# A change to a kernel

A Trainium2 kernel in raw Bass. Each change is traced through the code before it is run; then its result is given, and at the end why.

## The inputs

From the reference program:

~~~python
D_MODEL = 1024
BATCH = 1
SEQ = 256
DEPTH = 2
N_MIXERS = 2
HEAD_DIM = 64
ROPE_THETA = 10000.0
NORM_EPS = 1e-6
NSA_HEADS = 16
NSA_KV_HEADS = 4
CMP_LEN = 32
CMP_STRIDE = 16
CMP_HIDDEN = 256
SLC_LEN = 64
SLC_TOPK = 16
WIN_LEN = 512
FORCE_BONUS = 1e4
SLC_Q_CHUNK = 16
NSA_IN_DIM = NSA_HEADS * HEAD_DIM + 6 * NSA_KV_HEADS * HEAD_DIM + 3 * NSA_HEADS
SWA_HEADS = 16
SWA_KV_HEADS = 2
SWA_WINDOW = 128
SWA_IN_DIM = SWA_HEADS * HEAD_DIM + 2 * SWA_KV_HEADS * HEAD_DIM
Q_BLOCK = 128
D_FF = 2816
CONV_WIDTH = 3
N_A = (DEPTH + 1) // 2
N_B = DEPTH // 2
DEPTH_2 = 1
CHUNK = 64
N_META = 16
SB_HEADS = 8
SB_HEAD_DIM = 64
GLA_HEADS = 4
GLA_HEAD_DK = 128
GLA_HEAD_DV = 256
GATE_RANK = 16
GATE_TAU = 16.0
CONV_W = 3
N_BRANCHES = 2
EPS = 1e-6
SB_WIDTH = SB_HEADS * SB_HEAD_DIM
GLA_K_WIDTH = GLA_HEADS * GLA_HEAD_DK
GLA_V_WIDTH = GLA_HEADS * GLA_HEAD_DV
IN_TOTAL = 3 * SB_WIDTH + 2 * GLA_K_WIDTH + 2 * GLA_V_WIDTH + GATE_RANK + N_BRANCHES * D_MODEL
def setup_inputs(seed=0):
    out = dict(first_inputs(seed))
    for name, value in second_inputs(seed + 1).items():
        if name != "x":
            out[name + "_2"] = value
    return out
def setup_inputs(seed=0):
    import zlib
    import numpy as np
    out = dict(_drawn_inputs(seed))
    spreads = {}
    factors = {'nsa_cmp_pe': 4.558,
     'norm_mix': 3.288,
     'gla_head_norm_2': 5.003,
     'norm_mix_post_2': 3.481,
     'norm_ffn_pre_2': 3.195,
     'conv_b_2': 5.111,
     'norm_ffn_post_2': 17.368,
     'swa_b_o': 3.485}
    for name, (base, spread) in spreads.items():
        noise = np.random.default_rng([zlib.crc32(name.encode()), seed]).standard_normal(out[name].shape)
        drawn = base * np.exp(spread * noise) if base else spread * noise
        out[name] = __import__('jax').numpy.asarray(drawn.astype(out[name].dtype))
    for name, factor in factors.items():
        out[name] = (out[name] * factor).astype(out[name].dtype)
    return out
~~~

## The kernel

This version passes the check below. Parts that the changes do not touch are left out, as marked.

~~~python
import concourse.bass as bass
from concourse import mybir
from contextlib import ExitStack
import numpy as np
F32 = mybir.dt.float32
F32R = mybir.dt.float32r
BF16 = mybir.dt.bfloat16
U16 = mybir.dt.uint16
ALU = mybir.AluOpType
ACT = mybir.ActivationFunctionType
AX = mybir.AxisListType
D, SEQ, META = 1024, 256, 16
SLAB = 2048
T1, T2 = SEQ, SEQ + META
KC = D // 128
# ... lines 16 to 24 left out
LEAD = META - 2
# ... lines 26 to 40 left out
    def put(a, cols, name, v):
        a[:, cols[name][0]:cols[name][1]] = v
# ... lines 43 to 74 left out
    def put(table, c, vector):
        v = np.asarray(vector, np.float32).reshape(-1, 128).T
        tab[:, table, c:c + v.shape[1]] = v
# ... lines 78 to 94 left out
def build(nc, A, out):
    ctx = ExitStack()
    with ctx:
# ... lines 98 to 112 left out
        ones = sb("ones", [128, 128])[:, :]
# ... lines 114 to 125 left out
        h2 = sb("h2", [128, KC, T2])
        xh, xl = sb("xh", [128, KC, T2], F32R), sb("xl", [128, KC, T2], F32R)
        sq = sb("sq", [128, 4, T2])
        rstd = sb("rstd", [128, T2])
        root = sb("root", [128, T2])
        eps_col = sb("eps_col", [128, 8])
# ... lines 132 to 140 left out
        AT_PLACE = 33
# ... lines 142 to 168 left out
        bank = [psum[:, 512 * i:512 * i + 512] for i in range(8)]
# ... lines 170 to 172 left out
        first_sq = [sq[:, c, 0:T1] if c < 4 else big[:, (AT_PLACE + 2 * KC + c - 4) * T1:(AT_PLACE + 2 * KC + c - 3) * T1] for c in range(KC)]
# ... lines 174 to 225 left out
        post_gain = big[:, 52 * T2 - D:52 * T2]
        y_gained = xT[:, :, :].rearrange("p c t -> p (c t)")[:, 0:2 * D].rearrange("p (b n) -> p b n", b=2)
# ... lines 228 to 237 left out
        proj_done, proj_taken, down_part = map(sem, ("proj_done", "proj_taken", "down_part"))
        xh_even, xh_odd, xl_ready, sq_ready, ss_step, ss_moved, ss_total, root_ready = map(sem, (
            "xh_even", "xh_odd", "xl_ready", "sq_ready", "ss_step", "ss_moved", "ss_total", "root_ready"))
# ... lines 241 to 261 left out
        h2_even, h2_odd, normed = map(sem, ("h2_even", "h2_odd", "normed"))
# ... lines 263 to 294 left out
        def plain(w, c0, c1, k=KC):
            slab(k, c1 - c0, [(lambda v: v, rows(w)[:, :, c0:c1])], max(1, (c1 - c0) // 128))
# ... lines 297 to 311 left out
        for c0 in (1024, 1280, 0, 256, 512, 768):
            plain(w_in, c0, c0 + 256)
        plain(w_in, 2560, 2608)
        for c0 in (1536, 2048, 1792, 2304):
            plain(w_in, c0, c0 + 256)
        for c0 in range(0, 1024, 256):
            plain(A["nsa_w_o"][0], c0, c0 + 256)
        gu = A["ffn_w_gu"]
        ffn_at = [updown(gu[0][:, 0:DFF], gu[0][:, DFF:2 * DFF], A["ffn_w_down"][0])]
        M_SWA = len(split_at)
        w_qkv = A["swa_w_qkv"][0]
        for c0 in (1024, 0, 256, 512, 768):
            plain(w_qkv, c0, c0 + 256)
        for c0 in range(0, 1024, 256):
            plain(A["swa_w_o"][0], c0, c0 + 256)
        ffn_at.append(updown(gu[1][:, 0:DFF], gu[1][:, DFF:2 * DFF], A["ffn_w_down"][1]))
        M_IN2 = len(split_at)
        w2_in = A["w_in_2"][0]
        for c0 in range(0, 3584, 256):
            plain(w2_in, c0, c0 + 256)
        plain(w2_in, 4608, 4624)
        for c0 in range(3584, 4608, 256):
            plain(w2_in, c0, c0 + 256)
        for c0 in range(4624, 6672, 256):
            plain(w2_in, c0, c0 + 256)
        M_SBO = len(split_at)
        for c0 in (0, 512):
            plain(A["w_sb_out_2"][0], c0, c0 + 512, k=4)
        M_GLO = len(split_at)
        for w in (A["w_gla_out_2"][0], A["w_o_2"][0]):
            for c0 in range(0, 1024, 256):
                plain(w, c0, c0 + 256)
        ffn_at.append(updown(A["w_ffn_up_2"][0], A["w_ffn_gate_2"][0], A["w_ffn_down_2"][0], done=2))
        ups = [(gu[0][:, 0:DFF], gu[0][:, DFF:2 * DFF]), (gu[1][:, 0:DFF], gu[1][:, DFF:2 * DFF]),
               (A["w_ffn_up_2"][0], A["w_ffn_gate_2"][0])]
        def hidden(v, T):
            return v[:, :, :].rearrange("p f t -> p (f t)")[:, 0:FC * T].rearrange("p (f t) -> p f t", t=T)
        N_NSA = 0
        N_NSA_O = 21
        N_FFN = [29, 29 + 52 + 10 + 8, 0]
        N_SWA = N_FFN[0] + 52
        N_SWA_O = N_SWA + 10
        N_IN2 = N_FFN[1] + 52
        N_SBO = N_IN2 + 36 + 1 + 16
        N_GLO = N_SBO + 8
        N_WO2 = N_GLO + 8
# ... lines 358 to 364 stand in the diff
            def put(self, ins, signal=None):
                s = self.own if signal is None else signal
                self.count[id(s)] = self.count.get(id(s), 0) + 1
                ins.then_inc(s, 1)
                self.last = (s, self.count[id(s)])
            def skip(self, signal, n):
                self.count[id(signal)] = self.count.get(id(signal), 0) + n
                self.last = (signal, self.count[id(signal)])
            def settle(self):
                self.eng.wait_ge(*self.last)
        act_step, dve_step, pool_step = sem("act_step"), sem("dve_step"), sem("pool_step")
        def each(ap, n, axis=1):
            v = ap.unsqueeze(axis)
            return v.broadcast_to([*v.shape[:axis], n, *v.shape[axis + 1:]])
        NSA = [(8, 1), (9, 1), (10, 0), (11, 0)] + [(i, 1) for i in range(8)] + [(16, 0), ("k", 0), ("k", 2), ("k", 4), ("k", 6),
               (12, 0), (13, 0), (14, 0), (15, 0)]
        SWA = [("k", 0), (9, 0)] + [(i, 1) for i in range(8)]
        TOP = LEVELS + 2
        def later(v, b):
            return v.rearrange("p (q h b) -> p q h b", h=2, b=b)[:, :, 1, :]
        def is_roped(entry):
            return entry[0] == "k" or entry[1] == 1
        STREAMS = {0: 0, 1: 1, 2: 2, 3: 3, 5: 4, 7: 5}
        NSA_ROPED, SWA_ROPED = 14, 9
        V_SWA = 24
        def nsa_part(p):
            return p // 3, p % 3
        def nsa_copied(p):
            ci, kind = nsa_part(p)
            return (at_pt_act, ci + 1) if kind == 2 else (at_pt, 2 * ci + kind + 1)
        def blocks_of(v):
            return v[:, 0:SW].rearrange("p (b k) -> p b k", b=3)[:, :, 0:128]
        def swa_copied(ci, a):
            return (at_pt_act, 8 + ci + 1) if a else (at_pt, 16 + ci + 1)
        def out_bank(ci, nsa):
            return 2 + ci % 2 if nsa else ci % 2
        def bank_of(n):
            for l in range(3):
# ... lines 403 to 430 left out
        def _(sp):
# ... lines 432 to 436 left out
            def issue_ffn(l):
# ... lines 438 to 441 left out
                if l == 2:
                    sp.wait_ge(mix_full, 8)
                    sp.dma_start(post_gain, A["norm_ffn_post_2"][0].unsqueeze(0).broadcast_to([128, D])).then_inc(post_loaded, 16)
# ... lines 445 to 480 left out
            for tb, c0, c1, count in ((0, 0, D, 2), (1, 0, 512, 3), (1, 512, D, 4)):
                sp.wait_ge(y_taken, count)
                sp.dma_start(out[0][128 * tb:128 * tb + 128, c0:c1], o_sb[:, tb, c0:c1]).then_inc(out_stored, 16)
            sp.wait_ge(out_stored, 16 * 3)
        @block.tensor
        def _(pe):
# ... lines 487 to 512 left out
                          source[0][:, :, t0:T], True).then_inc(proj_done, 1)
                line["n"] += 1
            def chunk_pair(parts, T, ready=None, t0=0):
                n = line["n"]
                pe.wait_ge(proj_taken, max(bank_free(n), bank_free(n + 1)))
                for k in range(KC):
                    if ready is not None:
                        pe.wait_ge(ready[0], ready[1] + k + 1)
                    for c in range(2):
                        high_terms(bank[bank_of(n + c)][:, t0:T], parts, k, slice(128 * c, 128 * c + 128), xh[:, k, t0:T],
                                   xl[:, k, t0:T], k == 0)
                pe.wait_ge(w_lo, parts[2] + 1)
                for c in range(2):
                    low_terms(bank[bank_of(n + c)][:, t0:T], parts, [(k, k) for k in range(KC)], slice(128 * c, 128 * c + 128),
                              xh[:, :, t0:T], True).then_inc(proj_done, 1)
                line["n"] += 2
            def out_opening(m0, ready, k0, k1):
                n, parts = line["n"], (view(w_h, m0 % 2, KC, 256), None)
                if k0 == 0:
                    pe.wait_ge(w_hi, m0 + 1)
                for k in range(k0, k1):
                    pe.wait_ge(ready[0], ready[1] + k + 1)
                    for c in range(2):
                        high_terms(bank[bank_of(n + c)][:, 0:T1], parts, k, slice(128 * c, 128 * c + 128), at_h[:, k, :], at_l[:, k, :],
                                   k == 0)
            def out_closing(m0):
                n, parts = line["n"], (None, view(w_l, m0 % 2, KC, 256))
                pe.wait_ge(w_lo, m0 + 1)
                for c in range(2):
                    low_terms(bank[bank_of(n + c)][:, 0:T1], parts, [(k, k) for k in range(KC)], slice(128 * c, 128 * c + 128),
                              at_h, True).then_inc(proj_done, 1)
                line["n"] += 2
            def turn(ins, signal):
                for dst, src in ins:
                    k = src.shape[0]
                    last = nc.tensor.transpose(dst, src, ident[0:k, 0:k])
                last.then_inc(signal, 1)
            def sum_squares(i, T, c0, c1, t0=0):
# ... lines 551 to 564 stand in the diff
                if l == 1:
                    pe.wait_ge(sq_sum, 3)
                    mm(bank[7][:, T1:2 * T1], ones, sqb[:, 0, 0:T1], start=False, stop=False, skip_group_check=True)\
                        .then_inc(ss_step, 1)
            def sum_rest(l):
                for c in range(4, 8):
                    pe.wait_ge(sq_rest, 4 * l + c - 3)
                    mm(bank[7][:, 0:T1], ones, sq[:, c % 4, 0:T1], start=False, stop=c == 7, skip_group_check=True).then_inc(ss_step, 1)
                    if l == 1:
                        pe.wait_ge(sqb_rest, c - 3)
                        mm(bank[7][:, T1:2 * T1], ones, sqb[:, c % 4, 0:T1], start=False, stop=c == 7, skip_group_check=True)\
                            .then_inc(ss_step, 1)
            def opening(m, T, l, stream, t0=0):
                n = line["n"]
                k_wide = sizes[split_at[m]]
                parts = view(w_h, m % 2, *k_wide), view(w_l, m % 2, *k_wide), m
                pe.wait_ge(proj_taken, max(bank_free(n), bank_free(n + 1)))
                for half in range(2):
                    if half:
                        if l == 0:
                            sum_rest(l)
                        pe.wait_ge(w_hi, m + 1)
                    else:
                        pe.wait_ge(half_hi, l + 1)
                    for c in range(2):
                        for k in range(4 * half, 4 * half + 4):
                            if c == 0:
                                pe.wait_ge(xl_ready, 8 * stream + k + 1)
                            high_terms(bank[bank_of(n + c)][:, t0:T], parts, k, slice(128 * c, 128 * c + 128), xh[:, k, t0:T],
                                       xl[:, k, t0:T], k == 0)
                    if half:
                        pe.wait_ge(w_lo, m + 1)
                    else:
                        pe.wait_ge(half_lo, l + 1)
                    for c in range(2):
                        last = low_terms(bank[bank_of(n + c)][:, t0:T], parts, [(k, k) for k in range(4 * half, 4 * half + 4)],
                                         slice(128 * c, 128 * c + 128), xh[:, :, t0:T], half == 1)
                        if half:
# ... lines 603 to 606 left out
            def first_opening():
                parts = view(w_h, 0, KC, 256), view(w_l, 0, KC, 256)
                for half in range(2):
# ... lines 610 to 619 left out
                    if half:
                        group_sums(0, 0)
                        group_sums(0, 4)
# ... lines 623 to 718 left out
            for _ in range(20):
                mm(bank[6][:, 0:128], ones, ones, start=True, stop=True, skip_group_check=True)
# ... lines 721 to 723 left out
            for n in range(2, 21):
# ... lines 725 to 727 left out
                chunk(parts, 0 if n == 12 else n % 2 if n < 12 else (n - 13) % 2, KC, 48 if n == 12 else 128, T1,
                      beside={2: (4, lambda: group_total(0)), 20: (5, second_opening)}.get(n))
                if n == 5:
                    pe.wait_ge(meta_sqsum, 1)
                    mm(bank[6][:, 0:META], ones, meta_rstd[:, :], start=True, stop=True).then_inc(meta_ss, 1)
# ... lines 733 to 838 left out
            def out_proj(m0, ready, T, norm, K=KC, source=(xh, xl), t0=0, between=None):
                for c in range(8):
# ... lines 841 to 846 left out
                        out_closing(m0)
                    elif norm not in (1, 3, 6) or c > 1:
                        chunk(parts, c % (16 // K), K, 128, T, ready if c == 0 else None, source, t0)
                    if norm == 6 and c >= 2:
                        sum_squares(norm, T, c - 2, c - 1, t0)
                    if norm in GROUPED and c == 4:
                        group_sums(norm, 0)
                    if between is not None and c == 1:
                        between()
                if norm == 6:
                    sum_squares(norm, T, 6, 8, t0)
            def h_turn(c):
                for tb in range(2):
                    last = nc.tensor.transpose(bank[H_BANK[tb, c // 4]][:, 128 * (c % 4):128 * (c % 4) + 128],
                                               h2[:, c, META + 128 * tb:META + 128 * tb + 128], ident)
                    if c % 4 == 3:
                        last.then_inc(h_turned, 1)
            m7 = ffn_at[2][1]
            SPANS = [(LEAD, T2), (META, T2)]
            def half_of(f, q):
                a, b = SPANS[q]
                return bank[2 * f + q][:, a:b], slice(128 * q, 128 * q + 128), slice(a, b)
            def block_terms(k):
                pe.wait_ge(xh_odd if k % 2 else xh_even, 4 * STREAMS[7] + k // 2 + 1)
                if k == 0:
                    pe.wait_ge(w_lo, m7 + 1)
                for w in (w_h, w_l):
                    for q in range(2):
                        dst, cols, at = half_of(0, q)
                        mm(dst, view(w, m7 % 2, KC, 256)[:, k, cols], xh[:, k, at], start=k == 0 and w is w_h, stop=False)
            def first_slabs():
                def terms(f, q, w, x, first=False, last=False):
                    dst, cols, at = half_of(f, q)
                    for k in range(KC):
                        if x is xl and f == 0:
                            pe.wait_ge(xl_ready, 8 * STREAMS[7] + k + 1)
                        ins = mm(dst, view(w, (m7 + f) % 2, KC, 256)[:, k, cols], x[:, k, at], start=first and k == 0,
                                 stop=last and k == KC - 1)
# ... lines 885 to 890 stand in the diff
                    terms(0, q, w_h, xl, last=True).then_inc(proj_done, 1)
                for q in range(2):
                    terms(1, q, w_h, xl)
                pe.wait_ge(w_lo, m7 + 2)
                for q in range(2):
                    terms(1, q, w_l, xh, last=True).then_inc(proj_done, 1)
            def down_tokens():
                m0, hh, hl = ffn_at[2][1] + FC, hidden(hid_h, T1), hidden(hid_l, T1)
                def high(g, tb, ks, parts):
                    for k in range(*ks):
                        for x in (hh, hl):
                            mm(bank[y_bank(g, tb)], x[:, k, 128 * tb:128 * tb + 128], parts[0][:, k - ks[0], :],
                               start=k == 0 and x is hh, stop=False)
                def low(g, tb, ks, parts):
                    for k in range(*ks):
                        last = mm(bank[y_bank(g, tb)], hh[:, k, 128 * tb:128 * tb + 128], parts[1][:, k - ks[0], :],
                                  start=False, stop=k == FC - 1)
                    return last
                for g in range(2):
                    for part, ks in enumerate(DOWN_PARTS[0:6 if g == 0 else 4]):
                        parts = split(m0 + 6 * g + part)
                        if g == 0:
                            pe.wait_ge(hidden_ready, 2 * FC + ks[1])
                        for tb in range(2):
                            high(g, tb, ks, parts)
                        pe.wait_ge(w_lo, parts[2] + 1)
                        for tb in range(2):
                            last = low(g, tb, ks, parts)
                            if ks[1] == FC:
                                last.then_inc(proj_done, 1)
                        if ks[1] < FC:
                            last.then_inc(down_part, 1)
                for tb in range(2):
                    for part in (4, 5):
                        ks = DOWN_PARTS[part]
                        parts = split(m0 + 6 + part)
                        high(1, tb, ks, parts)
                        if tb == 0:
# ... lines 929 to 931 left out
            def ffn(l, norm, t0, t1, T=T1):
# ... lines 933 to 936 left out
                def first_up(i):
                    parts = view(w_h, m0 % 2, KC, 256), view(w_l, m0 % 2, KC, 256), m0
                    pe.wait_ge(w_hi, m0 + 1)
                    for k in range(KC):
                        if k == KC - 1:
                            group_sums(i, 4)
# ... lines 943 to 947 left out
                    for q in range(2):
                        if q:
                            group_total(i)
# ... lines 951 to 1032 left out
            def project2(c0, c1):
                for c in range(c0, c1):
# ... lines 1035 to 1147 left out
                    if lv < 2:
                        pe.wait_ge(vt_taken, 7 + 5 + lv)
                    for n in range(GN):
                        last = mm(bank[6 + lv % 2][0:16, 16 * n:16 * n + 16], k[:, n, 256:T2], q[:, n, 256:T2],
                                  start=True, stop=True, skip_group_check=True)
                last.then_inc(g_att, 1)
            level(0)
            for lv in range(1, TOP + 1):
                if lv > 1:
                    project2(31 + 2 * lv, 33 + 2 * lv)
                level(lv)
            project2(51, 52)
            pe.wait_ge(g_sel, TOP + 1)
            for o in range(8):
                n, dv = o // 2, o % 2
                b = bank[2 + o % 4]
                if o >= 4:
                    pe.wait_ge(go_taken, o - 3)
                cols = slice(256 * n + 128 * dv, 256 * n + 128 * dv + 128)
                mm(b[:, LEAD:T2], gv_tok[:, 0, cols], att0[:, n, LEAD:T2], start=True, stop=True, skip_group_check=True)
                mm(b[:, 128:T2], gv_tok[:, 1, cols], att1[:, n, :], start=False, stop=True, skip_group_check=True)
                mm(b[:, 256:T2], gv_tok[0:16, 2, cols], att2[0:16, n, :], start=False, stop=True, skip_group_check=True)\
                    .then_inc(go_done, 1)
            project2(52, 53)
            for n in range(GN):
                for dv in range(2):
                    pe.wait_ge(go_sq, 2 * n + dv + 1)
                    mm(bank[6][32 * n:32 * n + 32, LEAD:T2], ones[:, 0:32], (g_tmp if n >= 2 else sq)[:, (2 * n + dv) % 4, LEAD:T2],
                       start=dv == 0, stop=dv == 1, skip_group_check=True).then_inc(go_ss, 1)
            def spread():
                pe.wait_ge(go_inverse, 1)
                pe.wait_ge(go_taken, 8)
                for n in range(GN):
                    mm(bank[2 + n][:, LEAD:T2], ones[32 * n:32 * n + 1, 0:128], go_rs[32 * n:32 * n + 1, LEAD:T2],
                       start=True, stop=True).then_inc(go_spread, 1)
            out_proj(M_SBO, (z_out, 0), T2, None, K=4, source=(z_h, z_lo), t0=LEAD, between=spread)
            out_proj(M_GLO, (go_ready, 0), T2, None, source=(go_h, go_l), t0=LEAD)
            out_proj(M_GLO + 4, (mix_ready, 0), T2, 6, t0=LEAD)
# ... lines 1186 to 1196 stand in the diff
        def _(act):
            line = Line(act, act_step)
            fn = nc.scalar.activation
            def high(m):
                n = split_at[m]
                act.wait_ge(raw_loaded[n % 2], loaded[n])
                if m >= 2:
                    act.wait_ge(*used[m - 2])
                size = sizes[n][0] * sizes[n][1]
                fn(w_h[:, m % 2, 0:size], raw[:, n % 2, 0:size], ACT.Copy).then_inc(w_hi, 1)
            def high_halves(m):
                n = split_at[m]
                act.wait_ge(raw_loaded[n % 2], loaded[n])
                act.wait_ge(*used[m - 2])
                half = sizes[n][0] * sizes[n][1] // 2
                for at, signal in ((slice(0, half), half_hi), (slice(half, 2 * half), w_hi)):
                    fn(w_h[:, m % 2, at], raw[:, n % 2, at], ACT.Copy).then_inc(signal, 1)
            act.dma_start(vecs[:, 0, :], A["gain_c"]).then_inc(gain_loaded, 16)
            act.wait_ge(prepared, 1)
            fn(scrap[:, :], eps_col[:, 0:1], ACT.Sqrt)
            def high_piece(m, j):
                n = split_at[m]
                if j == 0:
                    act.wait_ge(raw_loaded[n % 2], loaded[n])
                    act.wait_ge(*used[m - 2])
                at = slice(512 * j, 512 * j + 512)
                fn(w_h[:, m % 2, at], raw[:, n % 2, at], ACT.Copy).then_inc(w_hi if j == 3 else piece_hi, 1)
            rope = {"k": 0}
            def preload_root():
                fn(scrap[:, :], eps_col[:, 0:1], ACT.Sqrt)
            def squares(i, T, src, ready, after=None, t0=0):
                for c in range(8):
                    if c == 0 and i:
                        preload_root()
                    act.wait_ge(*ready(c))
                    if c >= 4 and i:
                        act.wait_ge(ss_step, SS_AT[i] + c - 3)
                    moved = c % 2 and i in STREAMS and i > 0
                    if moved and c < 7:
                        line.put(fn(xh[:, c, t0:T], src[:, c, t0:T], ACT.Copy, scale=vec("g", 8 * i + c)), xh_odd)
                    line.put(fn(sq[:, c % 4, t0:T] if i else first_sq[c], src[:, c, t0:T], ACT.Square), sq_ready)
                    if moved and c == 7:
                        line.put(fn(xh[:, c, t0:T], src[:, c, t0:T], ACT.Copy, scale=vec("g", 8 * i + c)), xh_odd)
                    if after is not None:
                        after(c)
# ... lines 1242 to 1249 stand in the diff
                return lambda c: (proj_taken, n0 + c + 1)
            act.wait_ge(gain_loaded, 16)
            for half in range(2):
                at = slice(1024 * half, 1024 * half + 1024)
                for c in (4 * half + 1, 4 * half + 3):
                    act.wait_ge(x_loaded[c // 2], 16)
                    line.put(fn(xh[:, c, 0:T1], xT[:, c, 0:T1], ACT.Copy, scale=vec("g", c)), xh_odd)
                    if c % 4 == 1:
                        act.wait_ge(first_loaded[half], 16)
                        fn(w_h[:, 0, at], raw[:, 0, at], ACT.Copy).then_inc(w_hi if half else first_hi, 1)
            squares(0, T1, xT, lambda c: (x_loaded[c // 2], 16), lambda c: high(1) if c == 7 else None)
            def blocks(kv, j):
                for a in range(2):
                    for par in range(2):
                        for lh in range(2):
                            src = big1[64 * a:64 * a + 64, 8 + 2 * kv:10 + 2 * kv, :]\
                                .rearrange("p j (c l s) -> p j c l s", l=8, s=2)[:, :, lh:lh + NCMP, :, par]
                            dst = blkT[64 * par:64 * par + 64, kv, 8 * lh:8 * lh + 8, 0:60]\
                                .rearrange("p l (j a c) -> p a j c l", j=2, a=2)[:, a]
                            line.put(fn(dst[:, j], src[:, j], ACT.Copy), blk_ready if j else None)
            high(2)
            w2 = [A["nsa_cmp_w2"][0][kv].rearrange("(c p) d -> p c d", p=128) for kv in range(2)]
            for dst, src in ((w2k_sb[:, :, 0:64], w2[0]), (w2k_sb[:, :, 64:128], w2[0]), (w2v_sb, w2[1])):
                act.dma_start(dst, src).then_inc(small_loaded, 16)
            act.dma_start(sinks, A["swa_sinks"][0].unsqueeze(0).broadcast_to([128, 16])).then_inc(small_loaded, 16)
            high(3)
            act.wait_ge(proj_taken, 3)
            blocks(1, 0)
            high(4)
            act.wait_ge(proj_taken, 4)
            blocks(1, 1)
            act.wait_ge(roped, 2)
            for j in range(2):
                blocks(0, j)
            act.wait_ge(s45_in, 1)
            line.put(fn(s45[:, :], s45[:, :], ACT.Sqrt, bias=eps_col[:, 0:1]))
            act.wait_ge(meta_ss, 1)
            line.put(fn(meta_rstd[:, :], bank[6][:, 0:META], ACT.Sqrt, bias=eps_col[:, 0:1]), meta_root)
# ... lines 1288 to 1300 left out
            for kv in range(2):
                for hc in range(2):
                    line.put(fn(hidT[:, kv, hc, :], hid[:, hc, kv, 0:60], ACT.Gelu_apprx_tanh, bias=pe_b[:, hc, kv:kv + 1]), cmp_act)
# ... lines 1304 to 1312 left out
            line.put(fn(egate.rearrange("p a b -> p (a b)"), bank[5][:, 0:96], ACT.Exp, scale=-1.0), vt_taken)
            high(10)
            act.wait_ge(cmp_centered, 1)
            line.put(fn(c_e, c_s, ACT.Exp, scale=-1.0), cmp_exp)
# ... lines 1317 to 1323 left out
            def part_exp(p):
# ... lines 1325 to 1328 left out
                for k in range(2 if kind else 4):
                    w = 256 if kind else 128
                    src = bank[5 + kind][:, 256 * k:256 * k + 256] if kind else bank[4 + k // 2][:, 128 * (k % 2):128 * (k % 2) + 128]
                    ins = fn(S_p[:, p % 5, w * k:w * k + w], src, ACT.Exp, scale=-1.0, bias=st_neg[:, p % 4, k:k + 1],
# ... lines 1333 to 1363 left out
            def ffn(l, T, func):
                n0, m0 = ffn_at[l]
                def step(k, n, p, w0, b, slab, target, m, first, ahead=False):
# ... lines 1367 to 1372 left out
                    act.wait_ge(proj_taken, n + 1)
                    if not first:
                        act.wait_ge(conv_mid, k - 1)
                    fn(f_c1[:, p, 0:T], f_a[:, p, 0:T], ACT.Identity, scale=w0, bias=b).then_inc(c1_ready, 1)
                    if not ahead:
                        slab_high()
                    act.wait_ge(conv_ready, k + 1)
                    if not first:
                        act.wait_ge(hid_full, k - 1)
                    fn(f_s[:, p, 0:T], f_c3[:, p, 0:T], func).then_inc(act_ready, 1)
                def tap(name, f):
                    at = vcolc[name][0]
                    if isinstance(f, int):
                        return vecs[:, 1 + l, at + f:at + f + 1]
                    return vecs[:, 1 + l, bass.ds(f + at, 1)]
                for f in range(2):
                    step(FC * l + f, N_FFN[l] + 2 * f, f, tap("w0", f), tap("b", f), (n0 + f) % 2, loaded[n0 + f + 2],
                         (m0 + f) % 2, l == 0, l == 2 and f == 0)
                with act.Fori(0, (FC - 2) // 2) as i:
                    for j in range(2):
                        step(i * 2 + (FC * l + 2 + j), i * 4 + (N_FFN[l] + 4 + 2 * j), j, tap("w0", i * 2 + (2 + j)),
                             tap("b", i * 2 + (2 + j)), (n0 + j) % 2, i * 32 + loaded[n0 + 4 + j], (m0 + j) % 2, False)
            def down_last():
                m, n0 = ffn_at[2][1] + FC, N_FFN[2] + 44
                spare = sq[:, :, :].rearrange("p c t -> p (c t)")
                def square(g, tb):
                    act.wait_ge(proj_done, n0 + 2 * g + tb + 1)
                    line.put(fn(spare[:, 512 * tb:512 * tb + 512], bank[y_bank(g, tb)][:, :], ACT.Square,
                                accum_out=tok_ss[:, 2 * g + tb:2 * g + tb + 1]), sq_ready)
                    line.settle()
                for x in range(2, 8):
                    high(m + x)
                for tb in range(2):
                    square(0, tb)
                preload_root()
                for x in range(8, 12):
                    high(m + x)
                act.wait_ge(first_half, 1)
                for tb in range(2):
# ... lines 1412 to 1419 stand in the diff
                m = ffn_at[l][1] + FC
                t0 = META if l else 0
                preload_root()
                for x in range(2, 8):
                    high(m + x)
                def chunk_high(c):
                    act.wait_ge(proj_taken, N_FFN[l] + 44 + c + 1)
                    gain = g45[:, c:c + 1] if l else vec("g", 16 + c)
                    line.put(fn(xh[:, c, t0:t0 + T1], xT[:, c, 0:T1], ACT.Copy, scale=gain), xh_odd if c % 2 else xh_even)
                for c in range(4):
                    chunk_high(c)
                    line.put(fn(sq[:, c, 0:T1], xT[:, c, 0:T1], ACT.Square), sq_ready)
                    if l:
                        line.put(fn(sqb[:, c, 0:T1], xT[:, c, 0:T1], ACT.Square, scale=s45[:, c:c + 1]), sqb_ready)
                for x in range(8, 12):
                    high(m + x)
                high_halves(m + 12)
                for c in range(4, 8):
                    chunk_high(c)
                if l:
                    act.wait_ge(ss_step, SS_AT[4] + 2)
                    for c in range(4, 8):
                        line.put(fn(sqb[:, c % 4, 0:T1], xT[:, c, 0:T1], ACT.Square, scale=s45[:, c:c + 1]), sqb_rest)
                high(m + 13)
                if l:
                    act.wait_ge(ss_step, SS_AT[4] + 10)
                    line.put(fn(root[:, META:T2], bank[7][:, T1:2 * T1], ACT.Sqrt, bias=eps2_col[:, 0:1]), root_ready)
                    line.put(fn(rstd4, bank[7][:, 0:T1], ACT.Sqrt, bias=eps_col[:, 0:1]), root_ready)
                else:
                    act.wait_ge(ss_step, SS_AT[2] + 5)
                    line.put(fn(root[:, 0:T1], bank[7][:, 0:T1], ACT.Sqrt, bias=eps_col[:, 0:1]), root_ready)
            act.dma_start(late_in, A["late_c"]).then_inc(late_loaded, 16)
            ffn(0, T1, ACT.Silu)
            down_into(0)
            def pair_exp(i):
                act.wait_ge(at_neg, V_SWA + i + 1)
                if i >= 3:
                    act.wait_ge(at_turned, V_SWA + 2 * (i - 3) + 2)
                for a in range(2):
                    for qb in range(2):
                        at = slice(0, 129) if qb == 0 else slice(129, SW)
                        ins = fn(W_p[:, i % 3, a, at], bank[4 + 2 * (i % 2) + a][:, at], ACT.Exp, scale=-1.0,
                                 bias=st_neg[:, i % 4, 2 * qb + a:2 * qb + a + 1], accum_out=st_den[:, i % 4, 2 * qb + a:2 * qb + a + 1])
                line.put(ins, at_exp)
            for n in range(10):
# ... lines 1465 to 1467 left out
                if n < 2:
                    line.put(fn(t, t, ACT.Identity, bias=vec("bqkv", 8 + n)), biased)
                else:
                    line.put(fn(t, t, ACT.Identity, bias=nbq[:, n - 2:n - 1], scale=-SCALE), biased)
# ... lines 1472 to 1507 left out
            def z_final(i):
# ... lines 1509 to 1511 left out
                line.put(fn(z_w[:, i % 4, :], Z[i % 4][:, 0:ZW], ACT.Exp, scale=SCALE), z_weights)
# ... lines 1513 to 1516 left out
            for i in range(8):
# ... lines 1518 to 1520 left out
                line.put(fn(z_l[:, i % 2, :], z_a[:, i % 2, :], ACT.Exp, scale=-SCALE))
                line.settle()
                line.put(fn(z_l[:, i % 2, :], z_l[:, i % 2, :], ACT.Ln, bias=1.0), z_ln)
# ... lines 1524 to 1536 left out
            line.put(fn(ga, ga, ACT.Exp, scale=-1.0))
            line.settle()
            line.put(fn(ga, ga, ACT.Ln, bias=1.0), g_ln)
# ... lines 1540 to 1547 left out
            fn(scrap[:, :], eps_col[:, 0:1], ACT.Exp)
            gla_values(2, 4)
            for lv in range(1, TOP + 1):
                act.wait_ge(g_dist, lv)
                d = g_d[:, lv % 2, :]
                if lv == TOP:
                    d = d.rearrange("p (n t) -> p n t", n=GN)[:, :, 128:T2]
                line.put(fn(d, d, ACT.Exp, scale=-1.0 / 16), g_decay)
                if lv == 1:
                    gla_values(4, 6)
                if lv < TOP:
                    high(M_IN2 + 18 + lv)
            act.wait_ge(proj_taken, N_IN2 + 37)
            t = big2[:, 28:36, LEAD:T2]
            line.put(fn(t, t, ACT.Silu), gate_ready)
            high(M_IN2 + 27)
            for o in range(8):
                act.wait_ge(go_done, o + 1)
                line.put(fn((g_tmp if o >= 4 else sq)[:, o % 4, LEAD:T2], bank[2 + o % 4][:, LEAD:T2], ACT.Square), go_sq)
            act.wait_ge(proj_taken, N_IN2 + 45)
            t = big2[:, 36:44, LEAD:T2]
            line.put(fn(t, t, ACT.Sigmoid), gate_ready)
            preload_root()
            act.wait_ge(go_ss, 8)
            line.put(fn(go_rs[:, LEAD:T2], bank[6][:, LEAD:T2], ACT.Sqrt, scale=float(D // 256) / D / D, bias=eps3_col[:, 0:1]), go_root)
            high(M_IN2 + 28)
            def go_highs(a, b):
                for o in range(a, b):
                    act.wait_ge(go_full, o + 1)
                    line.put(fn(go_h[:, o, LEAD:T2], g_o[:, o, LEAD:T2], ACT.Copy), go_high)
            go_highs(0, 4)
            high(M_GLO)
            go_highs(4, 8)
            high(M_GLO + 1)
            act.wait_ge(proj_taken, N_IN2 + 53)
            t = big2[:, 44:52, LEAD:T2]
            line.put(fn(t, t, ACT.Sigmoid), gate_ready)
            for c in range(8):
                act.wait_ge(mix_full, c + 1)
                line.put(fn(xh[:, c, LEAD:T2], big2[:, 36 + c, LEAD:T2], ACT.Copy), mix_high)
                if c % 2:
                    high(M_GLO + 2 + c // 2)
# ... lines 1590 to 1596 stand in the diff
        def _(dve):
            line = Line(dve, dve_step)
            V = nc.vector
            def factor(i, T, t0=0):
                dve.wait_ge(root_ready, i + 1)
                line.put(V.reciprocal(rstd[:, t0:T], root[:, t0:T]))
                line.settle()
            def low(m):
                n = split_at[m]
                size = sizes[n][0] * sizes[n][1]
                dve.wait_ge(w_hi, m + 1)
                V.tensor_tensor(w_l[:, m % 2, 0:size], raw[:, n % 2, 0:size], w_h[:, m % 2, 0:size].bitcast(F32), ALU.subtract)\
                    .then_inc(w_lo, 1)
            def low_half(m, second, count):
                n = split_at[m]
                half = sizes[n][0] * sizes[n][1] // 2
                at = slice(half, 2 * half) if second else slice(0, half)
                if second:
                    dve.wait_ge(w_hi, m + 1)
                else:
                    dve.wait_ge(half_hi, count)
                V.tensor_tensor(w_l[:, m % 2, at], raw[:, n % 2, at], w_h[:, m % 2, at].bitcast(F32), ALU.subtract)\
                    .then_inc(w_lo if second else half_lo, 1)
            def stream_low(i, T, src, c, t0=0):
                dve.wait_ge(xh_odd if c % 2 else xh_even, 4 * STREAMS[i] + c // 2 + 1)
                line.put(V.scalar_tensor_tensor(out=xl[:, c, t0:T], in0=src[:, c, t0:T], scalar=vec("g", 8 * i + c),
                                                in1=xh[:, c, t0:T].bitcast(F32), op0=ALU.mult, op1=ALU.subtract), xl_ready)
            def take_query(n, dst):
                dve.wait_ge(proj_done, n + 1)
                line.put(V.scalar_tensor_tensor(out=dst, in0=bank[bank_of(n)][:, 0:T1], scalar=-SCALE, in1=rstd[:, 0:T1],
                                                op0=ALU.mult, op1=ALU.mult), proj_taken)
            def take(n, dst, M, T, signal=proj_taken, t0=0):
                dve.wait_ge(proj_done, n + 1)
                line.put(V.tensor_tensor(dst, bank[bank_of(n)][0:M, t0:T], rstd[0:M, t0:T], ALU.mult), signal)
            def first_low(half):
                at = slice(1024 * half, 1024 * half + 1024)
                if half:
                    dve.wait_ge(w_hi, 1)
# ... lines 1635 to 1753 left out
            def attention_low(ci, c0, nsa):
                dve.wait_ge(at_high, c0 + ci + 1)
# ... lines 1756 to 1851 left out
            def add_chunk(n0, c, bias=None):
                n = n0 + c
                dve.wait_ge(proj_done, n + 1)
                if bias is None:
                    line.put(V.tensor_tensor(xT[:, c, 0:T1], bank[bank_of(n)][:, 0:T1], xT[:, c, 0:T1], ALU.add), proj_taken)
                else:
                    line.put(V.scalar_tensor_tensor(out=xT[:, c, 0:T1], in0=bank[bank_of(n)][:, 0:T1], scalar=vec(bias, c),
                                                    in1=xT[:, c, 0:T1], op0=ALU.add, op1=ALU.add), proj_taken)
            def add_residual(n0, bias, norm, after):
                for c in range(8):
                    add_chunk(n0, c, bias)
# ... lines 1863 to 1917 left out
            def down_last():
# ... lines 1919 to 1927 left out
                line.put(V.tensor_scalar(tok_bias, tok_ss[:, 0:2], 1.0 / D, EPS, ALU.mult, ALU.add), first_half)
                lows(m + 7, m + 12)
                for tb in range(2):
                    gained(1, tb)
                    dve.wait_ge(root_ready, 9 + tb)
# ... lines 1933 to 1940 left out
                def put(c):
                    add_chunk(N_FFN[l] + 44, c)
# ... lines 1943 to 1985 left out
            dve.wait_ge(root_ready, 5)
            line.put(V.reciprocal(rstd[:, META:T2], root[:, META:T2]))
# ... lines 1988 to 1992 left out
            def take2(c0, c1, split=True):
                for c in range(c0, c1):
# ... lines 1995 to 2005 left out
                    if c == 2:
                        dve.wait_ge(root_ready, 6)
# ... lines 2008 to 2144 left out
            def sb_gate(c0, c1):
                for c in range(c0, c1):
# ... lines 2147 to 2193 left out
            def add_normed(i, t0, t1):
                factor(i, t1, t0)
                at = slice(T2 - (t1 - t0), T2)
                for c in range(8):
# ... lines 2198 to 2200 left out
                    line.put(V.tensor_tensor(h2[:, c, at], h2[:, c, at], g_tmp[:, c % 4, at], ALU.add),
                             h2_odd if c % 2 else h2_even)
# ... lines 2203 to 2214 left out
        def _(pool):
            line = Line(pool, pool_step)
            G = nc.gpsimd
            G.memset(eps_col[:, :], EPS)
            G.memset(eps2_col[:, :], EPS * EPS)
            G.memset(eps3_col[:, :], EPS / D / D)
            line.put(G.memset(ones, 1.0 / D), prepared)
# ... lines 2222 to 2234 left out
            G.tensor_copy(mask_b[:, 129:257], E("before"))
# ... lines 2236 to 2304 left out
            def down_into(l):
                pairs = [(sq, sq_ready, SQ_AT[4 if l else 2] + 4)] + ([(sqb, sqb_ready, 4)] if l else [])
# ... lines 2307 to 2313 left out
                for c in range(4, 8):
                    pool.wait_ge(proj_taken, N_FFN[l] + 44 + c + 1)
                    line.put(G.tensor_tensor(sq[:, c % 4, 0:T1], xT[:, c, 0:T1], xT[:, c, 0:T1], ALU.mult), sq_rest)
# ... lines 2317 to 2388 left out
            gains(7, T2, h2, lambda c: (h2_even, c // 2 + 1), LEAD)
# ... lines 2390 to 2393 left out
def kernel(**inputs):
# ... lines 2395 to 2420 left out
    out = nc.dram_tensor("out_0", (1, SEQ, D), _mybir.dt.float32, kind="ExternalOutput").ap()
# ... lines 2422 to 2424 left out
~~~

## The check

Each version is built for the chip and then run in the instruction-level simulator with its race detector on. The run must end, and the outputs must be finite and agree with the reference within bounds. A version can fail by a data race, a semaphore race, a deadlock, NaN or inf, wrong values, a read of memory that it has not written, or a refusal by the build. The simulator fills memory that was never written with NaN and refuses most reads of bytes that still belong to an earlier tile.

## Change 1, to the kernel above

~~~diff
--- before.py
+++ after.py
@@ -358,7 +358,7 @@
         N_FFN[2] = N_WO2 + 8
         SQ_AT = {0: 0, 1: 8, 2: 16, 3: 20, 4: 28, 6: 32, 7: 40, 8: 48}
         SS_AT = {0: 0, 1: 8, 2: 16, 3: 21, 4: 29, 6: 39, 7: 47, 8: 55}
-        GROUPED = (0, 1, 3)
+        GROUPED = (0, 1, 3, 7)
         class Line:
             def __init__(self, eng, own):
                 self.eng, self.own, self.count, self.last = eng, own, {}, None
@@ -551,14 +551,14 @@
                 for c in range(c0, c1):
                     pe.wait_ge(sq_ready, SQ_AT[i] + c + 1)
                     mm(bank[7][:, t0:T], ones, sq[:, c % 4, t0:T], start=c == 0, stop=c == 7).then_inc(ss_step, 1)
-            def group_sums(i, c0):
+            def group_sums(i, c0, T=T1, t0=0):
                 for g in range(4):
                     pe.wait_ge(sq_ready, SQ_AT[i] + c0 + g + 1)
-                    mm(bank[7][32 * g:32 * g + 32, 0:T1], ones[:, 0:32], sq[:, g, 0:T1] if i else first_sq[c0 + g],
+                    mm(bank[7][32 * g:32 * g + 32, t0:T], ones[:, 0:32], sq[:, g, t0:T] if i else first_sq[c0 + g],
                        start=c0 == 0, stop=c0 == 4, skip_group_check=True).then_inc(ss_step, 1)
-            def group_total(i):
+            def group_total(i, b=6, T=T1, t0=0):
                 pe.wait_ge(ss_moved, GROUPED.index(i) + 1)
-                mm(bank[6][:, 0:T1], ones, root[:, 0:T1], start=True, stop=True).then_inc(ss_total, 1)
+                mm(bank[b][:, t0:T], ones, root[:, t0:T], start=True, stop=True).then_inc(ss_total, 1)
             def sum_first(l):
                 pe.wait_ge(sq_sum, 1 if l == 0 else 2)
                 mm(bank[7][:, 0:T1], ones, sq[:, 0, 0:T1], start=True, stop=False, skip_group_check=True).then_inc(ss_step, 1)
@@ -885,6 +885,7 @@
                     return ins
                 pe.wait_ge(w_hi, m7 + 2)
                 terms(1, 0, w_h, xh, first=True)
+                group_total(7, 7, T2, LEAD)
                 pe.wait_ge(h_tok_ready, 1)
                 terms(1, 1, w_h, xh, first=True)
                 for q in range(2):
@@ -1186,11 +1187,14 @@
             keep_busy(4, 19)
             pe.wait_ge(proj_taken, N_FFN[2])
             for c in range(8):
-                sum_squares(7, T2, c, c + 1, LEAD)
+                if c == 4:
+                    group_sums(7, 0, T2, LEAD)
+                pe.wait_ge(h2_odd if c % 2 else h2_even, c // 2 + 1)
                 h_turn(c)
                 if c:
                     block_terms(c - 1)
             block_terms(7)
+            group_sums(7, 4, T2, LEAD)
             first_slabs()
             ffn(2, 8, LEAD, T2)
         @block.scalar
@@ -1242,8 +1246,10 @@
                 act.wait_ge(ss_step, SS_AT[i] + 8)
                 if i in GROUPED:
                     line.put(fn(root[:, t0:T], bank[7][:, t0:T], ACT.Copy), ss_moved)
+                    if i == 7:
+                        take_h(0, 1)
                     act.wait_ge(ss_total, GROUPED.index(i) + 1)
-                    line.put(fn(root[:, t0:T], bank[6][:, t0:T], ACT.Sqrt, scale=float(D // 32), bias=eps_col[:, 0:1]), root_ready)
+                    line.put(fn(root[:, t0:T], bank[7 if i == 7 else 6][:, t0:T], ACT.Sqrt, scale=float(D // 32), bias=eps_col[:, 0:1]), root_ready)
                 else:
                     line.put(fn(root[:, t0:T], bank[7][:, t0:T], ACT.Sqrt, bias=eps_col[:, 0:1]), root_ready)
             def taken(n0):
@@ -1412,8 +1418,8 @@
                     square(1, tb)
                     line.put(fn(tok_root[:, tb:tb + 1], tok_ss[:, 2 + tb:3 + tb], ACT.Sqrt, scale=1.0 / D, bias=tok_bias[:, tb:tb + 1]),
                              root_ready)
-            def take_h():
-                for tb, half in ((1, 1), (0, 0), (1, 0), (0, 1)):
+            def take_h(a, b):
+                for tb, half in ((1, 1), (0, 0), (1, 0), (0, 1))[a:b]:
                     act.wait_ge(h_turned, 4)
                     line.put(fn(h_tok[:, tb, 512 * half:512 * half + 512], bank[H_BANK[tb, half]][:, :], ACT.Copy), h_tok_ready)
             def down_into(l):
@@ -1590,7 +1596,7 @@
             squares(6, T2, xT, taken(N_WO2), lambda c: high(M_GLO + 6 + c // 2) if c in (1, 3, 5) else None, t0=LEAD)
             high(M_GLO + 9)
             squares(7, T2, h2, lambda c: (h2_odd if c % 2 else h2_even, c // 2 + 1), t0=LEAD)
-            take_h()
+            take_h(1, 4)
             ffn(2, T1, ACT.Gelu_apprx_tanh)
             down_last()
         @block.vector
~~~

### Trace

1. The hunks, in order.
 - `GROUPED` gains 7, so `GROUPED.index(7)` is 3. Indices of 0, 1 and 3 stay 0, 1, 2.
 - `group_sums` and `group_total` gain column bounds and a bank, with defaults equal to the old values. They touch bank 7, bank `b`, `root`, `ss_step`, `ss_moved` and `ss_total`.
 - `first_slabs` gains `group_total(7, 7, T2, LEAD)` between `terms(1, 0, w_h, xh...)` and the wait on `h_tok_ready`.
 - The norm-7 loop loses `sum_squares`. It gains `group_sums(7, 0, ...)` at c=4, a wait on `h2_odd`/`h2_even`, and `group_sums(7, 4, ...)` after `block_terms(7)`.
 - `squares` calls `take_h(0, 1)` for i=7 and reads bank 7 for the square root.
 - `take_h` is sliced by `[a:b]`, and the later call becomes `take_h(1, 4)`.

2. Arithmetic of the grouped form. `ones` holds 1/D. Rows 32g..32g+31 of bank 7 get (sum of `sq` chunks g and g+4)/D. `group_total` sums 128 rows, thus 32 copies of each group, and divides by D: 32·total/D². The scale `float(D // 32)` is 32, and 32·32 = 1024 = D, so total/D results, the same mean as before. Columns are `LEAD:T2` = 14:272 in the sums, copy, total and root, so no unwritten column of `root` is read. Output starts are partitions 0, 32, 64, 96, and 258 fp32 columns lie within one bank.

3. Accumulation bits in bank 7. The first four sums have `start=True`, each in its own quadrant; the last four have `start=False`. The Trainium skill's PSUM page says that a first matmul clears one bank over only the quadrants written, so g=1 does not disturb g=0. Does anything write bank 7 between the two halves? `block_terms` writes `half_of(0, q)`, banks 0 and 1. `h_turn` writes `H_BANK`, whose table is left out. The old loop accumulated norm 7 in bank 7 from c=0 to c=7 among these same full-bank transposes of 512 columns in total, which would have overwritten columns 14:272; hence those four banks exclude 7. They also exclude 0 and 1 (accumulating meanwhile). Bank 7 is undisturbed.

4. Semaphore counts. `SQ_AT[7]` = 40: the first half waits for `sq_ready` 41 to 44, the second 45 to 48. `SS_AT[7]` = 47: the first half raises `ss_step` to 51, the second to 55. ACT for c=4 waits for `SS_AT[i] + c - 3` = 48, for c=7 51, and at the end 55. All are supplied, and norm 8 still starts at 55. Slot `sq[:, 0]` is overwritten by c=4 only after 48, which is the read of g=0. The other slots follow the same pattern.

5. Can the loop lock? c=0 to 3: PE waits for `h2` chunks 0..3, turns them, and `block_terms(0..2)` needs `xh` chunks and `w_lo` `m7 + 1`. At c=4 `group_sums(7, 0)` precedes every other c=4 action and needs only squares 0..3, which ACT makes without any `ss_step` wait. That frees ACT for c=4..7. `block_terms(3)` follows. At the end `block_terms(7)` needs `xh_odd` for chunk 7, which ACT issues right after the c=7 square and before its wait for 55. Then `group_sums(7, 4)` gives 55. No cycle here.

6. Does `root_ready` now depend on DVE work queued behind the factor for norm 7? The new prerequisites are `h_turn(7)`, `block_terms(6)`, `block_terms(7)`, `w_hi` `m7 + 2` and ACT's `take_h(0, 1)`. The `w_lo` `m7 + 1` wait sat in `block_terms(0)`, which the old PE order already put ahead of the sum for c=2, so it is not new. `xh` chunk 6 comes from Pool and chunk 7 from ACT. `m7` is `M_GLO + 8`, so `w_hi` `m7 + 2` is `high(M_GLO + 9)`, which ACT issues before `squares(7...)`. No DVE step is added to the chain.

7. The tail handshake. ACT: wait 55, copy bank 7 to `root` (`ss_moved`), `take_h(0, 1)` waiting `h_turned` 4, then wait `ss_total` 4. PE: `h_turn(3)` and `h_turn(7)` each increment twice, giving 4 before the tail; `terms(1, 0)`; wait `ss_moved` 4; total; wait `h_tok_ready` 1. Norms 0, 1 and 3 each gave one `ss_moved` and one `ss_total`, so 4 is the right value. PE's wait for `h_tok_ready` 1 is met by `take_h(0, 1)`, whose only wait is already satisfied. Neither side waits on something behind itself.

8. Races over bank 7 and `root`. `group_total` overwrites bank 7 after `ss_moved`, raised by the completion of the copy that reads it. The square root reads after `ss_total`, and overwrites `root` after the matmul that read it. Was `root` still being read for norm 6 when the copy comes? The DVE reciprocal for norm 6 is in `factor`, settled before `h2` is produced, and the squares wait for `h2`. Ordered.

9. Moving the first `take_h` ahead of the root removes one implication: `h_tok_ready` 1 no longer shows that ACT has finished reading bank 7. Could later PE work write bank 7 too early? The rest of `first_slabs` writes banks 0 to 3. Later slabs need `w_hi` above `m7 + 2`, raised by ACT in `ffn` after `squares` and `take_h(1, 4)`. The ACT queue is strict FIFO per the Trainium skill's PSUM page. Moreover ACT `ffn` waits on `proj_taken` of chunks that DVE scales by norm 7's factor, so `root_ready` is behind them. `bank_of` is left out, but this chain covers any bank.

10. The wait replacing `sq_ready` before `h_turn(c)`. ACT uses exactly `(h2_odd if c % 2 else h2_even, c // 2 + 1)`, and `add_normed` increments those on DVE's write of `h2`. So the transposed bytes are present. Earlier users of the transpose banks: `pe.wait_ge(proj_taken, N_FFN[2])` remains, and `h2` itself follows norm 6's root on ACT. Nothing that `sq_ready` protected is lost.

11. Python and order of the copies. `take_h` is defined after `squares` but before the i=7 call, and earlier calls do not reach the name. Slices `[0:1]` and `[1:4]` keep the four copies in their old order, so `h_tok_ready` counts keep their meaning. `h_tok`'s placement is left out; its first write still follows the wait for 55, and is only exchanged with the root, which the printed lines order on one engine.

12. The riskiest access is the total written back into bank 7 while ACT may be reading it. It closes with `pe.wait_ge(ss_moved, GROUPED.index(i) + 1)` on one side and `act.wait_ge(ss_total, GROUPED.index(i) + 1)` on the other. No fault was found in counts, order, values or liveness; the remaining doubt lies in the omitted placement lines. The forecast is a pass.

Verdict before the run: it passes the check (chance of passing: 88 in 100).

### Result

The version passed the check. It also gave the right result on a Trainium2 chip.

## Why change 1 passed

A near version failed with a data race:

~~~text
RaceCondition: Single-core race (core 0)
WRITE(h2) without proper synchronization with prior op READ(h2) which is PE instruction #6939, but this WRITE is only synchronized with PE instructions through #6919.
Prior Instruction I-6469 :  PE Matmult wait:S[proj_taken]>=228 out=[dt.float32@psum_set+2048:[[4096, 128], [1, 128]]] in=[dt.float32@early_set:[[926, 128], [1, 128]], dt.float32@h2_set+16:[[2176, 128], [1, 128]]] start_tensor_calc=True stop_tensor_calc=True is_transpose=True tile_size=(128, 128) tile_position=(0, 0) 
[cut]
~~~

From that version to this one:

~~~diff
--- before.py
+++ after.py
@@ -1190,4 +1190,5 @@
                 if c == 4:
                     group_sums(7, 0, T2, LEAD)
+                pe.wait_ge(h2_odd if c % 2 else h2_even, c // 2 + 1)
                 h_turn(c)
                 if c:
~~~

The change could most easily have broken at `h_turn(c)`. Before it, `sum_squares(7, T2, c, c + 1, LEAD)` made PE wait for `sq_ready` of chunk c. ACT squares that chunk only after `(h2_odd if c % 2 else h2_even, c // 2 + 1)`, so the transpose was ordered after the final write of `h2`. The change removes that call. `group_sums(7, 0, T2, LEAD)` comes only at c=4 and covers chunks 0 to 3, and `block_terms(c - 1)` waits for the previous chunk. What keeps chunk c ordered is the new `pe.wait_ge(h2_odd if c % 2 else h2_even, c // 2 + 1)`.

The near version differs by that one line. Its message names a PE transpose, I-6469, reading `h2_set+16` (chunk 0 from `META`) into `psum_set+2048` (bank 4), with `proj_taken` >= 228 as its printed wait. 228 is `N_FFN[2]`, the wait before the loop. The unsynchronized WRITE is not named; likely it is the in-place `h2` add in `add_normed`. The transpose could then run before the add.

The deciding rule, that a read of `h2` on PE needs a semaphore ordering against the write from another engine, rests on the message and, for independent engines, the Trainium skill's architecture page.

The trace in hindsight. The outcome and its grounds hold. Step 10 decided it: it matched the new wait with the one ACT uses and tied its increments to the `h2` write in `add_normed`. The recount agrees: `sq_ready` 41 to 48, `ss_step` 48 to 55, `h_turned` 4, columns 14:272, and 32·32 = 1024.

Step 12 ranked the bank 7 rewrite as riskiest; the near run broke at the wait of step 10.

Steps 3, 9, 10 and 11 lean on left-out lines: `H_BANK`, `bank_of`, the call of `add_normed`, and the placement of `h_tok`. The pass settles these in the simulator, and the separate chip run gave the right result.

To carry over. When a change removes or delays a matmul whose semaphore wait also ordered a following instruction, check what that wait implied about the follower's operand and that something else still orders the follower after the operand's producer, such as an explicit wait on that producer or on an engine that has itself waited for it.
